# A change to a kernel

A Trainium2 kernel in raw Bass. Each change is traced through the code before it is run; then its result is given, and at the end why.

## The inputs

From the reference program:

~~~python
D_MODEL = 1024
BATCH = 1
SEQ = 256
DEPTH = 2
N_A_LAYERS = DEPTH // 2
N_B_LAYERS = DEPTH - N_A_LAYERS
D_FF = 2816
FFN_HALF = 0.5
SSM_EXPAND = 2
SSM_D_INNER = SSM_EXPAND * D_MODEL
SSM_HEAD_DIM = 64
SSM_HEADS = SSM_D_INNER // SSM_HEAD_DIM
SSM_GROUPS = 4
SSM_STATE = 128
SSM_CONV = 4
SSM_CHUNK = 256
SSM_CONV_DIM = SSM_D_INNER + 2 * SSM_GROUPS * SSM_STATE
SSM_IN_DIM = SSM_D_INNER + SSM_CONV_DIM + SSM_HEADS
ATT_HEAD_DIM = 64
ATT_HEADS = D_MODEL // ATT_HEAD_DIM
ATT_KV_HEADS = ATT_HEADS // 8
ATT_GROUP = ATT_HEADS // ATT_KV_HEADS
ATT_WINDOW = 128
ATT_BLOCK = ATT_WINDOW
REL_BUCKETS = 32
REL_MAX_DIST = ATT_WINDOW
EPS = 1e-6
DEPTH_2 = 1
CHUNK = 64
MLA_HEADS = 8
MLA_Q_RANK = 384
MLA_KV_RANK = 256
MLA_NOPE = 64
MLA_ROPE = 32
MLA_V = 64
MLA_QK = MLA_NOPE + MLA_ROPE
ROPE_THETA = 10000.0
Q_BLOCK = 128
RWKV_HEADS = 8
RWKV_HEAD = 64
RWKV_DIM = RWKV_HEADS * RWKV_HEAD
W_LORA = 64
A_LORA = 64
G_LORA = 128
LN_X_EPS = 64e-5
IN_COLS = MLA_COLS + RWKV_COLS
def setup_inputs(seed=0):
    out = dict(first_inputs(seed))
    for name, value in second_inputs(seed + 1).items():
        if name != "x":
            out[name + "_2"] = value
    return out
def setup_inputs(seed=0):
    import zlib
    import numpy as np
    out = dict(_drawn_inputs(seed))
    spreads = {}
    factors = {'ssm_conv_b': 3.432,
     'kv_norm': 2.757,
     'k_norm': 4.32,
     'attn_norm': 4.977,
     'q_norm': 4.944,
     'sinks': 4.679,
     'g_mix_2': 3.111,
     'g_cq_2': 6.339,
     'g_ckv_2': 3.778,
     'g_qnorm_2': 6.551,
     'g_knorm_2': 5.996,
     'g_attn_out_2': 29.693,
     'w2_2': 3.633,
     'a0_2': 4.321,
     'k_k_2': 25.031,
     'k_a_2': 3.288,
     'ln_x_w_2': 53.821,
     'ln_x_b_2': 56.321,
     'g_ffn_2': 23.89}
    for name, (base, spread) in spreads.items():
        noise = np.random.default_rng([zlib.crc32(name.encode()), seed]).standard_normal(out[name].shape)
        drawn = base * np.exp(spread * noise) if base else spread * noise
        out[name] = __import__('jax').numpy.asarray(drawn.astype(out[name].dtype))
    for name, factor in factors.items():
        out[name] = (out[name] * factor).astype(out[name].dtype)
    return out
~~~

## The kernel

This version passes the check below. Parts that the changes do not touch are left out, as marked.

~~~python
import math
from contextlib import ExitStack
import numpy as np
import concourse.bass as bass
from concourse import mybir
F32 = mybir.dt.float32
F32R = mybir.dt.float32r
BF16 = mybir.dt.bfloat16
I32 = mybir.dt.int32
U32 = mybir.dt.uint32
ALU = mybir.AluOpType
ACT = mybir.ActivationFunctionType
AX = mybir.AxisListType
P = 128
T = 256
TT = T // P
D = 1024
# ... lines 18 to 21 left out
NEG = -1e30
GROUPS = 4
GHEADS = 8
HD = 64
# ... lines 26 to 31 left out
QK = ROPE + NOPE
THETA = 10000.0
LN_EPS = 64e-5
RC = 4
CH = T // RC
PH = 8
TOPK = 16
NKEYS = 128
SLOTS = 4
def layout(items):
    at, out = 0, {}
    for name, n in items:
        out[name] = (at, n)
# ... lines 45 to 53 stand in the diff
def constants():
    c = np.zeros((P, N_CONSTS), np.float32)
    def put(name, a):
        at, n = CONSTS[name]
        a = np.asarray(a, np.float32).reshape(a.shape[0], n)
        c[:a.shape[0], at:at + n] = a
# ... lines 60 to 67 left out
    mask = np.stack([np.where(tok[None, :] // 64 <= (b * P + i)[:, None] // 64, 0, NEG) for b in range(TT)], 1)
    put("mla_mask", np.concatenate([mask[:, 0, 0:P], mask[:, 1, :]], 1))
    r, t = (i % CH)[:, None], np.arange(CH)[None, :]
    put("up_strict", r < t)
# ... lines 72 to 83 stand in the diff
    for j in range(half):
        rot[NOPE + half + j, NOPE + j] = -1
        rot[NOPE + j, NOPE + half + j] = 1
    put("rot", rot)
# ... lines 88 to 96 left out
    put("outside", np.tile(np.where(inside, 0, NEG), (P, 1)))
# ... lines 98 to 103 left out
VECS, N_VECS = layout([
# ... lines 105 to 111 left out
def tiles(w, width=P):
# ... lines 113 to 115 left out
KEPT = 56
AWAY = NKEYS - KEPT
ROUTE_PRE = 3 * PH
PRE = ROUTE_PRE + 8
CHUNK = 16
NCHUNKS = T // CHUNK
GROUP = 8
# ... lines 123 to 153 left out
def program(nc, io, stages=STAGES):
# ... lines 155 to 160 left out
    def use(stage, slot, i=0, nth=0):
        before = sum(RING_PLAN[r][0] * RING_PLAN[r][1][slot] for r in ring_order[:ring_order.index(stage)])
# ... lines 163 to 165 left out
        before = sum(RING_PLAN[r][0] * RING_PLAN[r][1][slot] for r in order[:order.index(stage)])
# ... lines 167 to 169 left out
    def S(name):
        if name not in sems:
            sems[name] = ctx.enter_context(nc.semaphore(name))
        return sems[name]
    def sb(name, shape, dt=F32):
        return ctx.enter_context(nc.sbuf_tensor(name, shape, dt))
    with ctx:
        con = sb("con", [P, N_CONSTS])
# ... lines 178 to 189 left out
        bank = [ctx.enter_context(nc.psum_tensor(f"bank{i}", [P, 512], F32)) for i in range(8)]
# ... lines 191 to 193 left out
        ROT = bank[4:8]
        def C(name, a=0, b=None):
            at, n = CONSTS[name]
            return con[:, at + a:at + (n if b is None else b)]
        def V(name, a=0, b=None):
            at, n = VECS[name]
# ... lines 200 to 202 left out
        def area(at, *shape):
            n = int(np.prod(shape))
            a = arena[:, at:at + n]
            if len(shape) == 2:
                a = a.rearrange("p (a b) -> p a b", a=shape[0])
            if len(shape) == 3:
                a = a.rearrange("p (a b c) -> p a b c", a=shape[0], b=shape[1])
            return a
# ... lines 211 to 216 left out
        def load(sp, slot, src, stage, i=0, nth=0):
            sp.wait_ge(freed[slot], use(stage, slot, i, nth) + 1)
            sp.dma_start(ring[slot][:, 0:src.shape[-1]], src).then_inc(full[slot], 16)
# ... lines 220 to 223 left out
        def make_hi(act, slot, stage, i, nth=0):
            act.wait_ge(full[slot], (use(stage, slot, i, nth) + 1) * 16)
            act.wait_ge(split_read[slot], use_split(stage, slot, i, nth) + 1)
            act.activation(w_hi[slot][:, :], ring[slot][:, :], ACT.Copy).then_inc(hi_made[slot], 1)
        def make_lo(dve, slot, stage, i, nth=0):
            dve.wait_ge(hi_made[slot], use_split(stage, slot, i, nth) + 1)
            dve.tensor_tensor(w_lo[slot][:, :], ring[slot][:, :], w_hi[slot][:, :].bitcast(F32),
                              ALU.subtract).then_inc(freed[slot], 1)
# ... lines 232 to 255 left out
        def split_done(eng, slot, stage, i, nth=0):
            eng.wait_ge(split_read[slot], use_split(stage, slot, i, nth) + 2)
# ... lines 258 to 262 left out
        def project_split(pe, out, slot, stage, i, nth=0):
            multiplied(pe, slot, stage, i, nth)
            for c in range(DC):
                cols = slice(c * P, (c + 1) * P)
                mm = passes(pe, out, (w_hi[slot][:, cols], w_lo[slot][:, cols]), (u_hi[:, c, :], u_lo[:, c, :]),
                            c == 0, c == DC - 1)
            return mm.then_inc(split_read[slot], 1)
# ... lines 270 to 278 left out
        def project(pe, out, slot, width=P):
# ... lines 280 to 283 left out
        def close_into(pe, left, right, last=False):
# ... lines 285 to 372 left out
        def norm_vector(dve, s):
# ... lines 374 to 384 left out
            def lo(q):
# ... lines 386 to 420 left out
        def u_split_ready(eng, stage, quarters=4):
# ... lines 422 to 509 left out
        SYNC, POOL, SCALAR, VECTOR, TENSOR = {}, {}, {}, {}, {}
# ... lines 511 to 664 left out
        def ssm_vector(dve):
# ... lines 666 to 689 left out
            def decays(i):
                for r in range(GHEADS):
                    row = acum_all[:, bass.ds(GHEADS * i + r, 1), :]
# ... lines 693 to 729 left out
                dve.tensor_tensor(cb[:, :], TP[0][:, 0:384], C("causal"), ALU.mult)
# ... lines 731 to 984 left out
        R_, K_, V_ = mixed[:, 0:4, :], mixed[:, 4:8, :], mixed[:, 8:12, :]
# ... lines 986 to 988 left out
        p_now, p_prev, p_inv = area(14472, 4, T), area(15496, 4, T), area(16520, 4, T)
# ... lines 990 to 1010 stand in the diff
            for n in range(4):
                load(sp, n, io["rwkv_in"][n, :, :], "rwkv")
            u_split_ready(sp, "rwkv")
            sp.dma_start(w_wa, io["w_wa"]).then_inc(S("lora_loaded"), 16)
            sp.dma_start(w_g, io["w_g"]).then_inc(S("lora_loaded"), 16)
            for n in range(4, 14):
                load(sp, n % 7 % 4, io["rwkv_in"][n, :, :], "rwkv", n // 7, n % 7 // 4)
        def rwkv_tensor(pe):
            pe.wait_ge(S("h_updated"), 4 * upd["rwkv"] + 1)
# ... lines 1020 to 1027 left out
            for kind in range(3):
                for p in range(4):
                    cols = slice(p * P, (p + 1) * P)
                    left, right = ((w_wa[0:HD, cols], wa_act[0:HD, :]), (w_wa[HD:P, cols], wa_act[HD:P, :]),
# ... lines 1032 to 1034 left out
                mm.then_inc(S("lora_done"), 1)
            pe.wait_ge(S("kk_squared"), 1)
            for n in range(2):
                mm = pe.matmul(bank[6 + n][:, :], C("blk64"), flat(rw_tmp)[:, n * 512:(n + 1) * 512], start=True, stop=True)
            mm.then_inc(S("head_sums"), 1)
            pe.wait_ge(S("rk_ready"), 1)
            pe.wait_ge(S("kk_rooted"), 1)
# ... lines 1042 to 1112 stand in the diff
                for b in range(2):
                    mm = pe.matmul(bank[2 * n + b][:, :], C("blk64"), flat(src)[:, b * 512:(b + 1) * 512], start=True, stop=True)
# ... lines 1115 to 1118 left out
        def rwkv_scalar(act):
            for i in range(2):
                for n in range(7):
                    split_done(act, n % 4, "rwkv", i, n // 4)
                    act.activation(raw[:, 7 * i + n, 1:1 + T], bank[n][:, 0:T], ACT.Copy).then_inc(S("rw_evicted"), 1)
# ... lines 1124 to 1129 left out
            for kind, (dst, b0) in enumerate(((log_decay, "w0"), (a_gate, "a0"))):
                act.wait_ge(S("lora_done"), kind + 1)
# ... lines 1132 to 1135 left out
            act.wait_ge(S("lora_done"), 3)
# ... lines 1137 to 1139 left out
            act.activation(rw_tmp, kk, ACT.Square).then_inc(S("kk_squared"), 1)
# ... lines 1141 to 1143 left out
            act.activation(p_inv, cum, ACT.Exp, scale=-1.0).then_inc(S("p_ready"), 1)
            act.preload_act_table_set(LOG_AND_EXP)
            act.wait_ge(S("kk_steps"), 3)
# ... lines 1147 to 1171 stand in the diff
            for b in range(2):
                ins = rstd(act, flat(rw_tmp)[:, b * 512:(b + 1) * 512], bank[2 + b][:, :], HD, stat[:, 15:16])
            ins.then_inc(S("y_rw_rooted"), 1)
        def rwkv_vector(dve):
# ... lines 1176 to 1182 left out
            for i in range(2):
                for n in range(7):
# ... lines 1185 to 1188 left out
                    dve.scalar_tensor_tensor(mixed[:, m, :], mixed[:, m, :], V("mu", m, m + 1), raw[:, m, 1:1 + T],
                                             ALU.mult, ALU.add).then_inc(S("rw_mixed"), 1)
# ... lines 1191 to 1194 left out
            by_pair(kk, K_, "k_k").then_inc(S("kk_steps"), 1)
# ... lines 1196 to 1202 left out
            dve.tensor_tensor(p_prev, cum, log_decay, ALU.subtract).then_inc(S("kk_steps"), 1)
# ... lines 1204 to 1219 left out
            dve.tensor_tensor(kk_a, kk, a_gate, ALU.mult)
            dve.wait_ge(S("head_sums"), 2)
# ... lines 1222 to 1309 stand in the diff
            by_pair(y_rw, y_rw, "lnw", ALU.add, "lnb")
            dve.drain()
# ... lines 1312 to 1331 stand in the diff
        v_pairs = area(15104, 2, TT, P)
        mo_sq, mo_root = area(15616, T), area(15872, T)
        m_stat = area(16128, 2, 3, 2)
        mix_all = area(22664, 8, T)
        blocks = (slice(0, P), slice(P, 384))
# ... lines 1337 to 1354 stand in the diff
                for c in part:
                    mm = pe.matmul(ROT[b][:, 0:T], C("ones"), lat_sq[:, c, :], start=(c == part[0]), stop=(c == part[-1]))
# ... lines 1357 to 1361 left out
            def heads(i):
                G, slot = group(i), i % 2
# ... lines 1364 to 1366 left out
                for a in range(2):
                    for c in range(3):
                        at = (3 * a + c) * QK
                        mm = pe.matmul(G[a][Q_, 0:T], ring[slot][:, at:at + QK], lat[:, c, :], start=(c == 0), stop=(c == 2))
                    pe.matmul(G[a][Q_, T:512], C("ident", 0, QK)[K2, :], lat[K2, 5, :], start=True, stop=False)
                    for c in range(2):
                        at = (6 + 2 * a + c) * QK
                        mm = pe.matmul(G[a][Q_, T:512], ring[slot][:, at:at + QK], lat[:, 3 + c, :], start=False, stop=(c == 1))
                    mm.then_inc(S("mqk_done") if a == 0 else freed[slot], 1)
                for tt in range(TT):
                    for c in range(2):
                        at = i * 2 * P + c * P
# ... lines 1379 to 1415 left out
            def output_squares(i):
                pe.wait_ge(S("mo_squared"), i + 1)
                pe.matmul(group(i)[1][:, 0:T], C("blk64"), mo_sq, start=True, stop=True).then_inc(S("mo_summed"), 1)
# ... lines 1419 to 1422 left out
            for i in range(4):
# ... lines 1424 to 1431 left out
                    turn_halves(i + 1)
                output_squares(i)
# ... lines 1434 to 1444 stand in the diff
            act.wait_ge(S("lat_out"), 6)
            act.activation(lat_sq, lat[:, 0:5, :], ACT.Square).then_inc(S("lat_steps"), 1)
# ... lines 1447 to 1449 left out
            rstd(act, lat_root[:, 1, :], ROT[1][:, 0:T], MLA_KV, stat[:, 14:15]).then_inc(S("lat_steps"), 1)
            def group(i):
                return bank[4 * (i % 2):4 * (i % 2) + 4]
            def square(i):
# ... lines 1454 to 1460 left out
                act.activation(v_pairs[:, i % 2, :, :], group(i)[2][:, 0:T].rearrange("p (a b) -> p a b", a=TT),
                               ACT.Copy).then_inc(S("mv_out"), 1)
# ... lines 1463 to 1468 left out
            for i in range(4):
# ... lines 1470 to 1477 left out
                for a in range(2):
                    act.wait_ge(S("mp_turned"), 2 * i + a + 1)
                    act.activation(m_prob_t[:, a, :], group(i)[3 - a][:, 0:384], ACT.Copy).then_inc(S("mp_out"), 1)
# ... lines 1481 to 1486 left out
        def mla_vector(dve):
# ... lines 1488 to 1502 left out
            dve.tensor_scalar(cos_t, pos_f, -1.0, None, ALU.mult)
            dve.drain()
# ... lines 1505 to 1512 stand in the diff
                ins = dve.scalar_tensor_tensor(lat[:, c, :], lat[:, c, :], gain, lat_root[:, c // 3, :], ALU.mult, ALU.mult)
            ins.then_inc(S("lat_ready"), 1)
# ... lines 1515 to 1521 left out
            def queries_keys(i):
# ... lines 1523 to 1530 left out
                for a in range(2):
# ... lines 1532 to 1535 left out
                    dve.tensor_tensor(qk_rope[Q_, a, :], qk_cos[Q_, a, :], qk_sin[Q_, a, :], ALU.add).then_inc(S("mqk_ready"), 1)
# ... lines 1537 to 1540 left out
                    dve.scalar_tensor_tensor(m_prob[:, a, :], group(i)[a][:, 0:384], QK ** -0.5, C("mla_mask"), ALU.mult, ALU.add)
# ... lines 1542 to 1558 left out
        SYNC["mla"], TENSOR["mla"], SCALAR["mla"], VECTOR["mla"] = mla_sync, mla_tensor, mla_scalar, mla_vector
# ... lines 1560 to 1575 left out
        gelu_buf = area(peer_area + 2816, 2, T)
# ... lines 1577 to 1583 stand in the diff
        def block_no(ring, i, n):
# ... lines 1585 to 1596 left out
        def peer_sync(sp):
# ... lines 1598 to 1606 left out
            def ahead(n, i):
# ... lines 1608 to 1644 left out
        def peer_tensor(pe):
# ... lines 1646 to 1650 left out
            def head(i, more=True):
                pe.wait_ge(S("pq_out"), 2 * i + 4)
                pe.wait_ge(S("score_out"), i + 1)
                for tt in range(TT):
                    for n in range(2):
                        at = (2 * tt + n) * P
# ... lines 1657 to 1781 left out
        def peer_vector(dve):
# ... lines 1783 to 1840 left out
            def gate_block(n, ring, i, src, away=None):
# ... lines 1842 to 1847 left out
                def chunks(t):
                    return t.rearrange("p e (c t) -> p (e c) t", t=CHUNK)
# ... lines 1850 to 1868 left out
                    dve.tensor_tensor(one_b[:, g, :, :], C("iota").unsqueeze(1).broadcast_to([P, TG, NKEYS]),
                                      spread(choice_t[:, 1, bass.ds(token, TG)], NKEYS), ALU.is_equal)
                    for t in range(TG):
                        ins = dve.tensor_scalar(one_a[:, g, t, :], C("iota"), choice_t[:, 0, bass.ds(token + t, 1)],
                                                choice_t[:, 2, bass.ds(token + t, 1)], ALU.is_equal, ALU.mult)
# ... lines 1874 to 1890 left out
            for g in range(AWAY // GROUP):
                dve.wait_ge(S("gates_back"), 16 * (g + 1))
                final = g == AWAY // GROUP - 1
                at = GROUP * T * (g % (KEPT // GROUP))
# ... lines 1895 to 2027 left out
        "mla_in": tiles(rope_cols), "rwkv_in": tiles(w_in2[:, 672:]),
# ... lines 2029 to 2044 left out
    io = {k[3:]: nc.dram_tensor(k, a.shape, mybir.dt.from_np(a.dtype), kind="ExternalInput").ap()
          for k, a in arrays.items()}
# ... lines 2047 to 2050 left out
~~~

## The check

Each version is built for the chip and then run in the instruction-level simulator with its race detector on. The run must end, and the outputs must be finite and agree with the reference within bounds. A version can fail by a data race, a semaphore race, a deadlock, NaN or inf, wrong values, a read of memory that it has not written, or a refusal by the build. The simulator fills memory that was never written with NaN and refuses most reads of bytes that still belong to an earlier tile.

## Change 1, to the kernel above

~~~diff
--- before.py
+++ after.py
@@ -45,9 +45,9 @@
         at += n
     return out, at
 CONSTS, N_CONSTS = layout([
-    ("ident", P), ("ones", P), ("blk64", P), ("iota", P), ("causal", 384), ("mla_mask", 384),
+    ("ident", P), ("ones", P), ("iota", P), ("blk64", P), ("causal", 384), ("mla_mask", 384),
     ("up_strict", CH), ("up_incl", CH), ("whole", CH), ("low_strict", CH),
-    ("u16", P), ("l16", P), ("u32", P), ("l32", P), ("l64", P),
+    ("u16", CH), ("l16", CH), ("u32", CH), ("l32", CH), ("l64", CH), ("eye", CH),
     ("rot", QK), ("onehot", 384), ("outside", 384), ("half", 1),
     ("inv_freq", 1), ("is_rope", 1), ("not_rope", 1),
 ])
@@ -72,12 +72,12 @@
     put("up_incl", r <= t)
     put("whole", np.ones((P, CH)))
     put("low_strict", r > t)
-    a, b = i[:, None], i[None, :]
+    put("eye", r == t)
     for n, lo in ((16, 1), (32, 16), (64, 32)):
-        level = (a // n == b // n) & ((a // lo != b // lo) if lo > 1 else True) & (a < b)
-        put(f"l{n}", level.T)
+        level = (r // n == t // n) & ((r // lo != t // lo) if lo > 1 else True)
+        put(f"l{n}", level & (r > t))
         if n < 64:
-            put(f"u{n}", level)
+            put(f"u{n}", level & (r < t))
     put("iota", np.tile(np.arange(P), (P, 1)))
     half = ROPE // 2
     rot = np.zeros((QK, QK))
@@ -990,21 +990,26 @@
         a_gate, g_gate = area(17544, 4, T), area(18568, 4, T)
         kk, kk_a = area(19592, 4, T), area(20616, 4, T)
         rw_tmp, bonus, y_rw = area(21640, 4, T), area(22664, 4, T), area(23688, 4, T)
-        rights = area(26504, 4, 3, CH)
-        alpha, rho = rights[:, :, 0, :], rights[:, :, 1, :]
-        beta = area(24712, 4, CH)
-        diag_alpha, diag_beta, diag_kappa, diag_v = (area(at, 4, P) for at in (24968, 0, 512, 1024))
-        (U, UL, A, AL, A2, AL2, A4) = (area(5200 + 512 * n, 4, P) for n in range(7))
-        (AL4, A8, AL8, N) = (area(12424 + 512 * n, 4, P) for n in range(4))
-        NL = area(25992, 4, P)
-        v_st = area(1536, 4, CH)
-        of_kappa, of_beta = area(1792, 4, 3, CH), area(2560, 4, 2, CH)
-        lk_t, rk_t, kap_st = (of_kappa[:, :, n, :] for n in range(3))
-        rb_t, bet_st = (of_beta[:, :, n, :] for n in range(2))
-        g_st, s_neg, z_st = (area(3072 + 256 * n, 4, CH) for n in range(3))
+        def pairs(at, *shape):
+            return area(at, 4, 2, int(np.prod(shape)))
+        rights = [pairs(at, 3, CH) for at in (0, 24712)]
+        beta, kappa = pairs(21640, CH), pairs(22152, CH)
+        U, UL, A, AL, A2, AL2, A4 = (pairs(5200 + 512 * n, CH) for n in range(7))
+        AL4, NL = pairs(17544, CH), pairs(18056, CH)
+        N = [pairs(at, CH) for at in (4608, 26760)]
+        of_kappa = [pairs(at, 3, CH) for at in (1536, 11912)]
+        of_beta = [pairs(at, 2, CH) for at in (3072, 13448)]
+        v_st = [pairs(at, CH) for at in (4096, 26248)]
+        z_st, g_st, s_neg = (area(27272 + 256 * n, 4, CH) for n in range(3))
         halves = (slice(0, HD), slice(HD, P))
-        def quarters(b, n=4):
-            return b[:, :].rearrange("p (a b) -> p a b", a=n)
+        lat = area(5200, 6, T)
+        LATENT = (bank[0], bank[1], bank[2], bank[3], bank[5], bank[6])
+        def third(t, n):
+            return t[:, :, :, n * CH:(n + 1) * CH]
+        def all_of(t):
+            return t.rearrange("p q c x -> p (q c) x")
+        def row(t):
+            return t.rearrange("p q c x -> p (q c x)")
         def flat(t):
             return t.rearrange("p a b -> p (a b)")
         def rwkv_sync(sp):
@@ -1042,71 +1047,137 @@
             for n in range(2):
                 mm = pe.matmul(bank[6 + n][:, :], C("blk64"), flat(bonus)[:, n * 512:(n + 1) * 512], start=True, stop=True)
             mm.then_inc(S("head_sums"), 1)
-            with pe.Fori(0, RC) as c:
-                def gram(banks, left):
-                    for p in range(4):
-                        mm = pe.matmul(bank[banks[p // 2]][:, (p % 2) * 192:(p % 2 + 1) * 192], left[:, p, :],
-                                       rights[:, p, :, :].rearrange("p a b -> p (a b)"), start=True, stop=True)
-                    mm.then_inc(S("gram_done"), 1)
-                pe.wait_ge(S("chunk_ready"), 2 * c + 1)
-                gram((2, 3), diag_beta)
-                pe.wait_ge(S("diag_ready"), c + 1)
-                pe.wait_ge(S("chunk_ready"), 2 * c + 2)
+            def tile64(b, at, *products):
+                for a in halves:
+                    for n, (left, right) in enumerate(products):
+                        width = right.shape[-1]
+                        mm = pe.matmul(bank[b][a, at:at + width], left[a, :], right[a, :],
+                                       start=(n == 0), stop=(n == len(products) - 1))
+                return mm
+            eight = [(p, cc) for p in range(4) for cc in range(2)]
+            def level(*products):
+                for b, left, right in products:
+                    for j, (p, cc) in enumerate(eight):
+                        mm = tile64(b, j * CH, (left[:, p, cc, :], right[:, p, cc, :]))
+                mm.then_inc(S("inv_done"), 1)
+            def gram_beta(G):
+                pe.wait_ge(S("chunk_ready"), 2 * G + 1)
+                for p, cc in eight:
+                    mm = tile64(p, cc * 192, (beta[:, p, cc, :], rights[G][:, p, cc, :]))
+                mm.then_inc(S("gram_done"), 1)
+            def gram_alpha(G):
+                for j, (p, cc) in enumerate(eight):
+                    mm = tile64(5, j * CH, (rights[G][:, p, cc, 0:CH], beta[:, p, cc, :]))
+                mm.then_inc(S("gram_done"), 1)
+                for j, (p, cc) in enumerate(eight):
+                    at = (2 * G + cc) * CH
+                    mm = tile64(6, j * CH, (V_[:, p, at:at + CH], rights[G][:, p, cc, 2 * CH:3 * CH]))
+                mm.then_inc(S("rows_done"), 1)
+            def gram_kappa(G, cc):
+                pe.wait_ge(S("chunk_ready"), 2 * G + 2)
                 for p in range(4):
-                    mm = pe.matmul(bank[5][:, p * CH:(p + 1) * CH], diag_alpha[:, p, :], beta[:, p, :], start=True, stop=True)
+                    mm = tile64(2 + p // 2, (p % 2) * 192, (kappa[:, p, cc, :], rights[G][:, p, cc, :]))
                 mm.then_inc(S("gram_done"), 1)
+            def state_g(c):
+                G, cc = c // 2, c % 2
+                pe.wait_ge(S("lk_ready"), c + 1)
+                pe.wait_ge(S("rows_ready"), G + 1)
+                pe.wait_ge(S("z_ready"), c + 1)
                 for p in range(4):
-                    mm = pe.matmul(bank[4][:, p * CH:(p + 1) * CH], diag_v[:, p, :], rights[:, p, 2, :], start=True, stop=True)
-                mm.then_inc(S("rows_done"), 1)
-                gram((6, 7), diag_kappa)
-                def level(*products):
-                    for b, left, right in products:
-                        for p in range(4):
-                            mm = pe.matmul(bank[b][:, p * P:(p + 1) * P], left[:, p, :], right[:, p, :], start=True, stop=True)
-                    mm.then_inc(S("inv_done"), 1)
-                pe.wait_ge(S("inv_sum"), 6 * c + 1)
-                level((0, AL, A), (1, A, AL))
-                pe.wait_ge(S("lk_ready"), c + 1)
-                pe.wait_ge(S("rows_ready"), c + 1)
-                pe.wait_ge(S("z_ready"), c + 1)
-                pe.sem_inc(S("wait_held"), 1)
-                for p in range(4):
-                    for a in halves:
-                        out = bank[4][a, 256 + p * CH:256 + (p + 1) * CH]
-                        pe.matmul(out, alpha[a, p, :], z_st[a, p, :], start=True, stop=False)
-                        mm = pe.matmul(out, lk_t[a, p, :], v_st[a, p, :], start=False, stop=True)
+                    mm = tile64(4, p * CH, (rights[G][:, p, cc, 0:CH], z_st[:, p, :]),
+                                (of_kappa[G][:, p, cc, 0:CH], v_st[G][:, p, cc, :]))
                 mm.then_inc(S("g_done"), 1)
-                pe.wait_ge(S("inv_copied"), 5 * c + 1)
-                level((2, AL2, A2), (3, A2, AL2), (5, AL2, N), (6, A2, NL))
-                pe.wait_ge(S("inv_copied"), 5 * c + 2)
-                pe.wait_ge(S("inv_sum"), 6 * c + 2)
-                level((0, AL4, A4), (1, A4, AL4), (5, AL4, N), (6, A4, NL))
-                pe.wait_ge(S("inv_copied"), 5 * c + 3)
-                pe.wait_ge(S("inv_sum"), 6 * c + 3)
-                level((5, AL8, N), (6, A8, NL))
-                pe.wait_ge(S("inv_sum"), 6 * c + 4)
-                level((0, AL, N), (1, A, NL))
-                pe.wait_ge(S("inv_copied"), 5 * c + 4)
-                level((2, NL, A2), (3, N, A4))
-                pe.wait_ge(S("inv_sum"), 6 * c + 5)
-                level((0, AL, N))
-                pe.wait_ge(S("inv_copied"), 5 * c + 5)
-                level((1, NL, A2))
-                pe.wait_ge(S("inv_sum"), 6 * c + 6)
+            def state_s(c):
+                G, cc = c // 2, c % 2
+                pe.wait_ge(S("inv_sum"), 6 * G + 6)
                 pe.wait_ge(S("g_ready"), c + 1)
                 for p in range(4):
-                    mm = pe.matmul(bank[5][:, p * CH:(p + 1) * CH], N[:, p, :], g_st[:, p, :], start=True, stop=True)
+                    mm = tile64(4, 256 + p * CH, (N[G][:, p, cc, :], g_st[:, p, :]))
                 mm.then_inc(S("s_done"), 1)
+            def state_step(c):
+                G, cc = c // 2, c % 2
                 pe.wait_ge(S("s_ready"), c + 1)
-                pe.sem_inc(S("wait_held"), 1)
-                for b, products in ((6, ((z_st, rho), (v_st, rk_t), (s_neg, rb_t))),
-                                    (7, ((kap_st, v_st), (bet_st, s_neg)))):
-                    for p in range(4):
-                        for a in halves:
-                            for n, (left, right) in enumerate(products):
-                                mm = pe.matmul(bank[b][a, p * CH:(p + 1) * CH], left[a, p, :], right[a, p, :],
-                                               start=(n == 0), stop=(n == len(products) - 1))
-                    mm.then_inc(S("step_done"), 1)
+                if c:
+                    pe.wait_ge(S("y_kept"), c)
+                for p in range(4):
+                    mm = tile64(7, 256 + p * CH, (of_kappa[G][:, p, cc, 2 * CH:3 * CH], v_st[G][:, p, cc, :]),
+                                (of_beta[G][:, p, cc, CH:2 * CH], s_neg[:, p, :]))
+                mm.then_inc(S("step_done"), 1)
+                for p in range(4):
+                    mm = tile64(7, p * CH, (z_st[:, p, :], rights[G][:, p, cc, CH:2 * CH]),
+                                (v_st[G][:, p, cc, :], of_kappa[G][:, p, cc, CH:2 * CH]),
+                                (s_neg[:, p, :], of_beta[G][:, p, cc, 0:CH]))
+                mm.then_inc(S("step_done"), 1)
+            def invert(G, between):
+                NG = N[G]
+                pe.wait_ge(S("inv_sum"), 6 * G + 1)
+                pe.wait_ge(S("rows_ready"), G + 1)
+                level((5, AL, A), (6, A, AL))
+                between(1)
+                pe.wait_ge(S("inv_copied"), 5 * G + 1)
+                pe.wait_ge(S("gram_read"), G + 1)
+                level((2, AL2, A2), (3, A2, AL2), (0, AL2, NG), (1, A2, NL))
+                between(2)
+                pe.wait_ge(S("inv_copied"), 5 * G + 2)
+                pe.wait_ge(S("inv_sum"), 6 * G + 2)
+                level((5, AL4, A4), (6, A4, AL4), (0, AL4, NG), (1, A4, NL))
+                gram_kappa(G, 0)
+                between(3)
+                pe.wait_ge(S("inv_copied"), 5 * G + 3)
+                pe.wait_ge(S("inv_sum"), 6 * G + 3)
+                level((0, AL2, NG), (1, A2, NL))
+                pe.wait_ge(S("lk_ready"), 2 * G + 1)
+                gram_kappa(G, 1)
+                between(4)
+                pe.wait_ge(S("inv_sum"), 6 * G + 4)
+                level((5, AL, NG), (6, A, NL))
+                between(5)
+                pe.wait_ge(S("inv_copied"), 5 * G + 4)
+                pe.wait_ge(S("lk_ready"), 2 * G + 2)
+                level((2, NL, A2), (3, NG, A4))
+                between(6)
+                pe.wait_ge(S("inv_sum"), 6 * G + 5)
+                level((5, AL, NG))
+                between(7)
+                pe.wait_ge(S("inv_copied"), 5 * G + 5)
+                level((6, NL, A2))
+            def ahead_of_second(k):
+                if k == 7:
+                    gram_beta(1)
+                    state_g(0)
+            def first_states(k):
+                if k == 1:
+                    state_step(0)
+                if k == 2:
+                    state_g(1)
+                if k == 3:
+                    state_s(1)
+                if k == 4:
+                    state_step(1)
+                if k == 6:
+                    state_g(2)
+            gram_beta(0)
+            gram_alpha(0)
+            invert(0, ahead_of_second)
+            pe.wait_ge(S("inv_sum"), 6)
+            gram_alpha(1)
+            state_s(0)
+            invert(1, first_states)
+            def latent(n):
+                pe.wait_ge(S("inv_sum"), 12)
+                project_split(pe, LATENT[n][:, 0:T], n % 4, "mla", 0, n // 4)
+            state_s(2)
+            latent(0)
+            state_step(2)
+            latent(1)
+            state_g(3)
+            latent(2)
+            state_s(3)
+            latent(3)
+            state_step(3)
+            latent(4)
+            latent(5)
+            pe.wait_ge(S("lat_out"), 4)
             for n in range(2):
                 pe.wait_ge(S("y_rw_ready"), n + 1)
                 src = (y_rw, rw_tmp)[n]
@@ -1147,25 +1218,43 @@
             act.activation(rw_tmp, rw_tmp, ACT.Ln)
             act.drain()
             act.activation(rw_tmp, rw_tmp, ACT.Exp, scale=-0.5).then_inc(S("kk_rooted"), 1)
-            act.wait_ge(S("diag_zeroed"), 1)
-            act.drain()
-            with act.Fori(0, RC) as c:
-                for a in halves:
-                    act.activation(diag_v[a, :, a], V_[a, :, bass.ds(c * CH, CH)], ACT.Copy)
-                act.wait_ge(S("alpha_ready"), c + 1)
-                for a in halves:
-                    ins = act.activation(diag_alpha[a, :, a], alpha[a, :, :], ACT.Copy)
-                ins.then_inc(S("diag_ready"), 1)
-                act.wait_ge(S("rows_done"), c + 1)
-                act.activation(flat(v_st), bank[4][:, 0:256], ACT.Copy).then_inc(S("rows_ready"), 1)
-                for done, pairs in ((1, ((0, A2), (1, AL2))), (2, ((2, A4), (3, AL4))), (3, ((0, A8), (1, AL8))),
-                                    (5, ((0, A2), (1, A4))), (7, ((0, A2),))):
-                    act.wait_ge(S("inv_done"), 8 * c + done)
-                    for b, dst in pairs:
-                        ins = act.activation(flat(dst), bank[b][:, :], ACT.Copy)
-                    ins.then_inc(S("inv_copied"), 1)
-            for n in range(4):
-                make_hi(act, n, "mla", 0)
+            def copies(G, done, *moves):
+                act.wait_ge(S("inv_done"), 8 * G + done)
+                for b, dst in moves:
+                    ins = act.activation(row(dst), bank[b][:, :], ACT.Copy)
+                ins.then_inc(S("inv_copied"), 1)
+            def keep_y(c):
+                act.wait_ge(S("step_done"), 2 * c + 2)
+                act.activation(y_rw[:, :, c * CH:(c + 1) * CH], bank[7][:, 0:256].rearrange("p (a b) -> p a b", a=4),
+                               ACT.Copy).then_inc(S("y_kept"), 1)
+            for G in range(2):
+                act.wait_ge(S("rows_done"), G + 1)
+                act.activation(row(v_st[G]), bank[6][:, :], ACT.Copy).then_inc(S("rows_ready"), 1)
+                copies(G, 1, (5, A2), (6, AL2))
+                if G:
+                    keep_y(0)
+                copies(G, 2, (2, A4), (3, AL4))
+                copies(G, 3, (5, A2), (6, AL2))
+                for n in range(2) if not G else ():
+                    make_hi(act, n, "mla", 0)
+                if G:
+                    keep_y(1)
+                copies(G, 5, (5, A2), (6, A4))
+                for n in range(2, 4) if not G else ():
+                    make_hi(act, n, "mla", 0)
+                copies(G, 7, (5, A2))
+            def latent(n):
+                split_done(act, n % 4, "mla", 0, n // 4)
+                act.activation(lat[:, n, :], LATENT[n][:, 0:T], ACT.Copy).then_inc(S("lat_out"), 1)
+                if n < 2:
+                    make_hi(act, n, "mla", 0, 1)
+            latent(0)
+            keep_y(2)
+            for n in range(1, 4):
+                latent(n)
+            keep_y(3)
+            for n in range(4, 6):
+                latent(n)
             act.wait_ge(S("y_centred"), 1)
             act.activation(rw_tmp, y_rw, ACT.Square).then_inc(S("y_rw_ready"), 1)
             act.wait_ge(S("y_rw_summed"), 2)
@@ -1222,88 +1311,118 @@
             for b in range(2):
                 dve.tensor_tensor(flat(bonus)[:, b * 512:(b + 1) * 512], bank[6 + b][:, :],
                                   flat(V_)[:, b * 512:(b + 1) * 512], ALU.mult)
-            for m in (U, UL):
-                dve.memset(m, 0.0)
             dve.memset(z_st, 0.0).then_inc(S("z_ready"), 1)
             dve.wait_ge(S("p_ready"), 1)
             dve.drain()
-            def over_pairs(mask, n=4):
-                return mask.unsqueeze(1).broadcast_to([mask.shape[0], n, mask.shape[1]])
-            def pairs_of(b):
-                return bank[b][:, 0:384].rearrange("p (q n t) -> p q n t", q=2, n=3)
+            def over(mask, n):
+                return mask.unsqueeze(1).broadcast_to([P, n, mask.shape[1]])
+            def gram_of(b):
+                return bank[b][:, 0:384].rearrange("p (q x) -> p q x", q=2)
+            def whole(b):
+                return bank[b][:, :].rearrange("p (j x) -> p j x", j=8)
             masks = con[:, CONSTS["up_strict"][0]:CONSTS["up_strict"][0] + 3 * CH]
-            for a in halves:
-                dve.tensor_copy(rights[a, :, 2, :], over_pairs(C("ident")[a, a]))
-            dve.wait_ge(S("diag_zeroed"), 1)
-            dve.drain()
-            with dve.Fori(0, RC) as c:
-                now = bass.ds(c * CH, CH)
-                dve.tensor_tensor(alpha, p_prev[:, :, now], kk[:, :, now], ALU.mult).then_inc(S("alpha_ready"), 1)
-                dve.tensor_tensor(rho, p_now[:, :, now], R_[:, :, now], ALU.mult)
-                for left, x in ((diag_beta, kk_a), (diag_kappa, K_)):
-                    for a in halves:
-                        ins = dve.tensor_tensor(left[a, :, a], p_inv[a, :, now], x[a, :, now], ALU.mult)
-                    if left is diag_beta:
-                        ins.then_inc(S("chunk_ready"), 1)
-                dve.tensor_tensor(beta, p_inv[:, :, now], kk_a[:, :, now], ALU.mult).then_inc(S("chunk_ready"), 1)
-                dve.wait_ge(S("gram_done"), 3 * c + 1)
-                for a in halves:
-                    for b in range(2):
-                        dve.tensor_tensor(U[a, 2 * b:2 * b + 2, a], pairs_of(2 + b)[a, :, 0, :],
-                                          over_pairs(C("up_strict")[a, :], 2), ALU.mult)
-                dve.wait_ge(S("gram_done"), 3 * c + 2)
-                for a in halves:
-                    dve.tensor_tensor(UL[a, :, a], quarters(bank[5], 8)[a, 0:4, :], over_pairs(C("low_strict")[a, :]), ALU.mult)
-                dve.drain()
-                dve.tensor_tensor(A, U, over_pairs(C("u16")), ALU.mult)
-                dve.tensor_tensor(AL, UL, over_pairs(C("l16")), ALU.mult)
-                dve.drain()
-                dve.tensor_tensor(N, over_pairs(C("ident")), A, ALU.subtract)
-                dve.tensor_tensor(NL, over_pairs(C("ident")), AL, ALU.subtract).then_inc(S("inv_sum"), 1)
+            def prepare(G):
+                now = slice(2 * G * CH, 2 * (G + 1) * CH)
+                def chunks(t):
+                    return t[:, :, now].rearrange("p q (c x) -> p q c x", c=2)
+                dve.tensor_copy(all_of(third(rights[G], 2)), over(C("eye"), 8))
+                dve.tensor_tensor(third(rights[G], 0), chunks(p_prev), chunks(kk), ALU.mult)
+                dve.tensor_tensor(third(rights[G], 1), chunks(p_now), chunks(R_), ALU.mult)
+                dve.tensor_tensor(beta, chunks(p_inv), chunks(kk_a), ALU.mult).then_inc(S("chunk_ready"), 1)
+                dve.tensor_tensor(kappa, chunks(p_inv), chunks(K_), ALU.mult).then_inc(S("chunk_ready"), 1)
+            def grams(G):
+                NG = N[G]
+                dve.wait_ge(S("gram_done"), 4 * G + 1)
+                for b in range(4):
+                    dve.tensor_tensor(A[:, b, :, :], gram_of(b)[:, :, 0:CH], over(C("u16"), 2), ALU.mult)
+                dve.wait_ge(S("gram_done"), 4 * G + 2)
+                dve.tensor_tensor(all_of(AL), whole(5), over(C("l16"), 8), ALU.mult)
+                dve.tensor_tensor(all_of(UL), whole(5), over(C("low_strict"), 8), ALU.mult)
+                dve.drain()
+                dve.tensor_tensor(all_of(NG), over(C("eye"), 8), all_of(A), ALU.subtract)
+                dve.tensor_tensor(all_of(NL), over(C("eye"), 8), all_of(AL), ALU.subtract).then_inc(S("inv_sum"), 1)
+            def rest_of_grams(G):
+                for b in range(4):
+                    dve.tensor_tensor(U[:, b, :, :], gram_of(b)[:, :, 0:CH], over(C("up_strict"), 2), ALU.mult)
+                    ins = dve.tensor_tensor(of_beta[G][:, b, :, :], gram_of(b)[:, :, CH:3 * CH],
+                                            over(masks[:, CH:3 * CH], 2), ALU.mult)
+                ins.then_inc(S("gram_read"), 1)
+            def kappas(G, cc):
+                dve.wait_ge(S("gram_done"), 4 * G + 3 + cc)
                 for b in range(2):
-                    dve.tensor_tensor(of_beta[:, 2 * b:2 * b + 2, :, :].rearrange("p q n t -> p q (n t)"),
-                                      pairs_of(2 + b)[:, :, 1:3, :].rearrange("p q n t -> p q (n t)"),
-                                      over_pairs(masks[:, CH:3 * CH], 2), ALU.mult)
-                dve.wait_ge(S("gram_done"), 3 * c + 3)
-                for b in range(2):
-                    ins = dve.tensor_tensor(of_kappa[:, 2 * b:2 * b + 2, :, :].rearrange("p q n t -> p q (n t)"),
-                                            pairs_of(6 + b).rearrange("p q n t -> p q (n t)"), over_pairs(masks, 2), ALU.mult)
+                    ins = dve.tensor_tensor(of_kappa[G][:, 2 * b:2 * b + 2, cc, :], gram_of(2 + b), over(masks, 2), ALU.mult)
                 ins.then_inc(S("lk_ready"), 1)
-                def add(done, op, *pairs):
-                    dve.wait_ge(S("inv_done"), 8 * c + done)
-                    for m, b in pairs:
-                        ins = dve.tensor_tensor(m, m, quarters(bank[b]), op)
-                    return ins
-                add(2, ALU.add, (N, 5), (NL, 6)).then_inc(S("inv_sum"), 1)
+            def add(G, done, op, *moves):
+                dve.wait_ge(S("inv_done"), 8 * G + done)
+                for m, b in moves:
+                    ins = dve.tensor_tensor(all_of(m), all_of(m), whole(b), op)
+                return ins
+            def mask_level(n):
+                if n < 64:
+                    dve.tensor_tensor(all_of(A), all_of(U), over(C(f"u{n}"), 8), ALU.mult)
+                return dve.tensor_tensor(all_of(AL), all_of(UL), over(C(f"l{n}"), 8), ALU.mult)
+            def state_g(c):
                 dve.wait_ge(S("g_done"), c + 1)
-                dve.tensor_copy(flat(g_st), bank[4][:, 256:512]).then_inc(S("g_ready"), 1)
-                add(3, ALU.add, (N, 5), (NL, 6)).then_inc(S("inv_sum"), 1)
-                dve.tensor_tensor(A, U, over_pairs(C("u32")), ALU.mult)
-                dve.tensor_tensor(AL, UL, over_pairs(C("l32")), ALU.mult)
-                add(4, ALU.add, (N, 5), (NL, 6)).then_inc(S("inv_sum"), 1)
-                add(6, ALU.subtract, (N, 2), (NL, 3))
-                dve.tensor_tensor(AL, UL, over_pairs(C("l64")), ALU.mult).then_inc(S("inv_sum"), 1)
-                add(8, ALU.subtract, (N, 1)).then_inc(S("inv_sum"), 1)
+                dve.tensor_copy(flat(g_st), bank[4][:, 0:256]).then_inc(S("g_ready"), 1)
+            def state_s(c):
                 dve.wait_ge(S("s_done"), c + 1)
-                dve.tensor_scalar(flat(s_neg), bank[5][:, 0:256], -1.0, None, ALU.mult).then_inc(S("s_ready"), 1)
-                dve.wait_ge(S("step_done"), 2 * c + 1)
-                dve.tensor_copy(y_rw[:, :, now], bank[6][:, 0:256].rearrange("p (a b) -> p a b", a=4))
+                dve.tensor_scalar(flat(s_neg), bank[4][:, 256:512], -1.0, None, ALU.mult).then_inc(S("s_ready"), 1)
+            def state_z(c):
                 dve.wait_ge(S("step_done"), 2 * c + 2)
-                dve.tensor_tensor(flat(z_st), flat(z_st), bank[7][:, 0:256], ALU.add)
-                dve.drain()
-                end = p_now[:, :, bass.ds(c * CH + CH - 1, 1)]
+                dve.tensor_tensor(flat(z_st), flat(z_st), bank[7][:, 256:512], ALU.add)
+                dve.drain()
+                end = p_now[:, :, c * CH + CH - 1:c * CH + CH]
                 dve.tensor_tensor(z_st, z_st, end.broadcast_to([P, 4, CH]), ALU.mult).then_inc(S("z_ready"), 1)
-            dve.drain()
-            dve.sem_inc(S("y_rw_ready"), 1)
+            prepare(0)
+            grams(0)
+            rest_of_grams(0)
+            add(0, 2, ALU.add, (N[0], 0), (NL, 1)).then_inc(S("inv_sum"), 1)
+            add(0, 3, ALU.add, (N[0], 0), (NL, 1)).then_inc(S("inv_sum"), 1)
+            mask_level(32)
+            kappas(0, 0)
+            add(0, 4, ALU.add, (N[0], 0), (NL, 1)).then_inc(S("inv_sum"), 1)
+            kappas(0, 1)
+            prepare(1)
+            add(0, 6, ALU.subtract, (N[0], 2), (NL, 3))
+            mask_level(64).then_inc(S("inv_sum"), 1)
+            state_g(0)
+            add(0, 8, ALU.subtract, (N[0], 6)).then_inc(S("inv_sum"), 1)
+            grams(1)
+            state_s(0)
+            rest_of_grams(1)
+            state_z(0)
+            add(1, 2, ALU.add, (N[1], 0), (NL, 1)).then_inc(S("inv_sum"), 1)
+            state_g(1)
+            add(1, 3, ALU.add, (N[1], 0), (NL, 1)).then_inc(S("inv_sum"), 1)
+            state_s(1)
+            mask_level(32)
+            kappas(1, 0)
+            add(1, 4, ALU.add, (N[1], 0), (NL, 1)).then_inc(S("inv_sum"), 1)
+            state_z(1)
+            kappas(1, 1)
             for n in range(2):
                 make_lo(dve, n, "mla", 0)
+            add(1, 6, ALU.subtract, (N[1], 2), (NL, 3))
+            mask_level(64).then_inc(S("inv_sum"), 1)
+            state_g(2)
+            add(1, 8, ALU.subtract, (N[1], 6)).then_inc(S("inv_sum"), 1)
+            state_s(2)
+            make_lo(dve, 2, "mla", 0)
+            state_z(2)
+            make_lo(dve, 3, "mla", 0)
+            state_g(3)
+            make_lo(dve, 0, "mla", 0, 1)
+            state_s(3)
+            make_lo(dve, 1, "mla", 0, 1)
+            state_z(3)
+            dve.wait_ge(S("y_kept"), 4)
+            dve.drain()
+            dve.sem_inc(S("y_rw_ready"), 1)
             dve.wait_ge(S("y_rw_summed"), 1)
             for b in range(2):
                 part = flat(y_rw)[:, b * 512:(b + 1) * 512]
                 ins = dve.scalar_tensor_tensor(part, bank[b][:, :], -1.0 / HD, part, ALU.mult, ALU.add)
             ins.then_inc(S("y_centred"), 1)
-            for n in range(2, 4):
-                make_lo(dve, n, "mla", 0)
             dve.wait_ge(S("y_rw_rooted"), 1)
             dve.tensor_tensor(y_rw, y_rw, rw_tmp, ALU.mult)
             dve.drain()
@@ -1312,20 +1431,13 @@
             dve.tensor_tensor(y_rw, y_rw, bonus, ALU.add)
             dve.drain()
             dve.tensor_tensor(y_rw, y_rw, g_gate, ALU.mult).then_inc(S("y_rw_ready"), 1)
-        def rwkv_pool(pool):
-            pool.wait_ge(S("lora_done"), 3)
-            for m in (diag_alpha, diag_beta, diag_kappa):
-                pool.memset(m, 0.0)
-            pool.memset(diag_v, 0.0).then_inc(S("diag_zeroed"), 1)
-        POOL["rwkv"] = rwkv_pool
         SYNC["rwkv"], TENSOR["rwkv"], SCALAR["rwkv"], VECTOR["rwkv"] = rwkv_sync, rwkv_tensor, rwkv_scalar, rwkv_vector
         Q_, K2 = slice(0, QK), slice(NOPE, QK)
         uv_all = area(0, 4 * 2 * P)
         pos_i, pos_f = area(1024, T), area(1280, T)
         turns, cos_t, sin_t = area(1536, T), area(2048, T), area(2304, T)
-        lat = area(4096, 6, T)
-        lat_sq = area(5632, 5, T)
-        lat_root = area(6912, 2, T)
+        lat_sq = area(6736, 5, T)
+        lat_root = area(8016, 2, T)
         qk_sq, qk_root, qk_norm = (area(7424 + 1024 * n, 2, 512) for n in range(3))
         qk_cos, qk_sin, qk_rope = (area(10496 + 1024 * n, 2, 512) for n in range(3))
         m_prob, m_prob_t = area(13568, 2, 384), area(14336, 2, 384)
@@ -1337,18 +1449,14 @@
         def mla_sync(sp):
             for n in range(4):
                 load(sp, n, io["mla_in"][n, :, :], "mla")
-            sp.wait_ge(S("y_rw_ready"), 1)
+            for n in range(4, 6):
+                load(sp, n % 4, io["mla_in"][n, :, :], "mla", 0, n // 4)
+            sp.wait_ge(S("z_ready"), 4)
             sp.dma_start(uv_all.rearrange("p (i n) -> p i n", i=4), io["mla_uv"].rearrange("i p n -> p i n")).then_inc(S("mla_loaded"), 16)
             sp.dma_start(pos_i.bitcast(I32), io["positions"].broadcast_to([P, T])).then_inc(S("mla_loaded"), 16)
-            for n in range(4, 6):
-                load(sp, n % 4, io["mla_in"][n, :, :], "mla", 0, n // 4)
             for i in range(4):
                 load(sp, i % 2, io["mla_u"][i, :, :], "mla_heads", i // 2)
         def mla_tensor(pe):
-            for n in range(6):
-                if n >= 4:
-                    pe.wait_ge(S("lat_out"), n - 3)
-                project_split(pe, ROT[n % 4][:, 0:T], n % 4, "mla", 0, n // 4)
             pe.wait_ge(S("lat_out"), 6)
             pe.wait_ge(S("lat_steps"), 2)
             for b, part in enumerate((range(0, 3), range(3, 5))):
@@ -1434,11 +1542,6 @@
                 if more:
                     scores(i + 1)
         def mla_scalar(act):
-            for n in range(6):
-                split_done(act, n % 4, "mla", 0, n // 4)
-                act.activation(lat[:, n, :], ROT[n % 4][:, 0:T], ACT.Copy).then_inc(S("lat_out"), 1)
-                if n < 2:
-                    make_hi(act, n, "mla", 0, 1)
             act.wait_ge(S("angles_ready"), 1)
             act.activation(sin_t[Q_, :], sin_t[Q_, :], ACT.Sin)
             act.activation(cos_t[Q_, :], cos_t[Q_, :], ACT.Sin).then_inc(S("lat_steps"), 1)
@@ -1505,8 +1608,6 @@
             dve.tensor_tensor(cos_t, cos_t, pos_f, ALU.min)
             dve.drain()
             dve.tensor_scalar(cos_t, cos_t, C("half"), None, ALU.add).then_inc(S("angles_ready"), 1)
-            for n in range(2):
-                make_lo(dve, n, "mla", 0, 1)
             dve.wait_ge(S("lat_steps"), 3)
             for c in range(5):
                 gain = V("g_cq", c, c + 1) if c < 3 else V("g_ckv", c - 3, c - 2)
@@ -1577,7 +1678,7 @@
         gated_buf = area(peer_area + 3328, 2, T)
         pre_gelu = area(peer_area + 4864, PRE, T)
         bodies_b = RING_PLAN["peer_b"][0]
-        staged = [con[:, CONSTS["causal"][0] + s * AWAY * CHUNK:CONSTS["causal"][0] + (s + 1) * AWAY * CHUNK].rearrange(
+        staged = [con[:, CONSTS["blk64"][0] + s * AWAY * CHUNK:CONSTS["blk64"][0] + (s + 1) * AWAY * CHUNK].rearrange(
             "p (e t) -> p e t", t=CHUNK) for s in range(2)]
         gate_dram = nc.dram_tensor("gate_dram", (NCHUNKS, P, AWAY * CHUNK), F32, kind="Internal").ap()
         AHEAD = RING_PLAN["gate_u"][0]
~~~

### Trace

1. Hunks in order.
 - CONSTS: `iota` moves ahead of `blk64`; the five level masks go from 128 to 64 columns; `eye` is added.
 - constants(): masks rebuilt from `r` and `t`.
 - Areas: two chunk groups G; paired buffers; `lat` at 5200; `LATENT` banks 0,1,2,3,5,6.
 - rwkv_tensor: loop unrolled into gram, invert, state and latent calls on banks 0 to 7.
 - rwkv_scalar: `copies`, `keep_y`, `latent`, `make_hi`.
 - rwkv_vector: `prepare`, `grams`, `add`, `state_*`, `make_lo`.
 - Pool stage removed. `lat_sq`, `lat_root` moved. mla_sync waits on `z_ready`. mla projections leave the mla functions. `staged` starts at `blk64`.

2. Constants. From `blk64`, the columns are 128+384+384+256+384+96+384+384 = 2400, plus a few. `staged` takes 2*72*16 = 2304, so it fits. From `causal` only about 2275 remain, which explains the new base. `iota`, read by `peer_vector`, is now below the base. `blk64` is last seen in mla's `output_squares`; whether the omitted peer lines read it is not printed. `up_strict`, `up_incl`, `whole` are still adjacent for `masks`. l64 becomes r//32 != t//32 with r>t, which is right for a 64-row block.

3. Areas. Each pair buffer is 4*2*64 = 512 columns per `CH` block.
 - rights[0] 0-1536, of_kappa[0] 1536-3072, of_beta[0] 3072-4096, v_st[0] 4096-4608, N[0] 4608-5120.
 - U to A4 5200-8784. of_kappa[1] 11912-13448, of_beta[1] up to 14472, where `p_now` starts.
 - AL4 and NL fill 17544-18568, exactly `a_gate`, whose printed read is `kk_a`, earlier on DVE. beta and kappa fill `rw_tmp`.
 - rights[1] 24712-26248, v_st[1] to 26760, N[1] to 27272, z/g/s to 28040.

 No two live ones overlap. The arena's length and the places of `raw` and `mixed` are left out, so the new top at 28040 (formerly 27272) cannot be confirmed. Constants shrink by 256 columns.

4. First chunk group on PE. `gram_beta(0)` waits `chunk_ready` 1; the increment sits on beta, after all of rights[0]. It fills bank p, columns 0-384. `gram_alpha` fills bank 5 (512 columns) and bank 6 the transposed V. `gram_of(b)` reads [128,2,192], so `A[:, b, :, :]` is pair b. Each half's group closes before the next start flag, so clearing the bits of its bank and quadrants loses no open sum.

5. Inversion banks.
 - Level 1 (banks 5,6): waits `inv_sum` 1 (bank 5 read) and `rows_ready` 1 (bank 6 read).
 - Level 2 (2,3,0,1): `gram_read` 1.
 - Level 3 (5,6,0,1): `inv_copied` 2 and `inv_sum` 2.
 - `gram_kappa(0,0)` on 2,3 follows the ACT copies of A4 and AL4.
 - Level 4 (0,1): `inv_sum` 3. `gram_kappa(0,1)`: `lk_ready` 1.
 - Level 5 (5,6): the ACT copies were waited for at `inv_copied` 3.
 - Level 6 (2,3): `lk_ready` 2. Level 7 (5): `inv_copied` 4. Level 8 (6): `inv_sum` 5 follows level 6, and bank 6 was copied at `inv_copied` 4.

 A2 and AL2 now hold the eighth powers: copied after `inv_done` 3, when level 2 has finished reading them. The signs and pairs match the removed sequence.

6. Does DVE read its own results without a fence? N from one `add` feeds the next, but PE waits that `inv_sum` before producing the `inv_done` the next add awaits. U reaches `mask_level(32)` through `gram_read`, level 2 and `inv_done` 2. A and AL reach NG and NL behind `dve.drain()`.

7. Second group. `gram_beta(1)` overwrites banks 0-3 in between(7), after `inv_sum` 5, which follows DVE's reads of 0,1 (add 4) and 2,3 (add 6). beta and kappa are rewritten by `prepare(1)` after `kappas(0, 1)` waited `gram_done` 4. `gram_alpha(1)` on 5 and 6 waits `inv_copied` 5 and `inv_sum` 6. Gram counts are 5,6,7,8, matching `4 * G + 3 + cc`.

8. States. Bank 4 holds g at 0:256 and s at 256:512. PE's s write waits `g_ready`; the next g write waits `z_ready` c+1, which follows DVE's s read. g_st, s_neg and z_st are overwritten only after `s_done` or `step_done` 2c+2; the latter matters because the y product also reads z_st.

9. Bank 7 has two readers. `keep_y(c)` on ACT and `state_z(c)` on DVE both wait `step_done` 2c+2, then read columns 0:256 and 256:512. Nothing orders the two reads. The Trainium skill's PSUM page counts read against read by two engines on one bank and quadrant as a collision on silicon. The bytes are disjoint and neither read changes memory, so no data race in the ordinary sense follows; whether the simulator's detector counts two reads is not shown. PE's next write to bank 7 is held by `y_kept` c, and by `s_ready`, which follows `state_z`. This stays open as a risk.

10. Deadlock, G=1. DVE after add(0,8): grams(1) needs `gram_done` 6; PE issues it after `inv_sum` 6. state_s(0): PE's state_s follows. state_z(0) needs step_done 2: PE reaches state_step(0) after level 1, whose waits (`inv_sum` 7, `rows_ready` 2) are met. add(1,2): level 2 needs `inv_copied` 6, `gram_read` 2, both earlier. ACT's keep_y(0) precedes copies(1,2), and step 0 precedes level 2. Middle: state_step(1) needs `y_kept` 1 and `s_ready` 2; kappas(1,0) gives `lk_ready` 3 first. keep_y(1) comes before copies(1,5), and PE issues step 1 before level 5. End: `inv_copied` 10 and `inv_sum` 12 arrive.

11. Latents. latent(0) needs make_lo(0), issued before add(1,6). state_z(2) needs step_done 6, after latent(0). Slots 0 and 1 reload once make_lo frees them, and these loads stand before SP's `z_ready` wait. ACT latent(0) then makes hi for the reload, and DVE's make_lo(0, nth 1) comes after state_g(3). keep_y(2) sits after latent(0), keep_y(3) after latent(3), as PE issues them. latent(4) finds `freed`. No cycle.

 Banks: `inv_sum` 12 covers 0,1,2,3,6; bank 5's copy is `inv_copied` 10. The y sums on 0-3 wait `lat_out` 4. ROT banks 4 and 5 come after `lat_out` 6.

12. Early DMA over rights[0]. `uv_all` and `pos_i` write 0-1280. `z_ready` is 1 from the memset, so 4 means state_z(2), which waited step_done 6: PE has finished chunks 0, 1 and 2. rights[0] serves only 0 and 1. Ordered.

13. mla moves. lat 5200-6736 replaces U, UL, A, dead at `inv_sum` 12. lat_sq 6736-8016 and lat_root 8016-8528 now overlap qk_sq and qk_root. The last lat_root read carries `lat_ready`, and qk_sq follows head products of the scaled latents; the waiting line ahead of `heads` is left out. The removed Pool block's `diag_zeroed` waits are gone with it.

14. Weighing. No broken count, cycle, unwritten read or unordered write was found. Open are the unprinted arena length and the paired reads of bank 7. The riskiest new access, the DMA over rights[0], is closed by `sp.wait_ge(S("z_ready"), 4)`. The forecast is a pass; if not, a bank 7 conflict would come first.

Verdict before the run: it passes the check (chance of passing: 69 in 100).

### Result

The version failed with a data race.

~~~text
PsumBankConflict: PSUM bank conflict (core 0): Activation READ(bank7) and the earlier DVE READ(bank7) both use PSUM bank 7, partitions 0-31, and nothing orders them: the earlier instruction is DVE instruction #1286 and engine Activation is only synchronized with DVE instructions through #1277.
Prior Instruction I-4858 : DVE TensorTensor wait:S[step_done]>=2 out=[dt.float32@arena_set+27272:[[28064, 128], [1, 256]]] in=[dt.float32@arena_set+27272:[[28064, 128], [1, 256]], dt.float32@bank7_set+256:[[512, 128], [1, 256]]] op=AluOpType.add 
Current Instruction I-2304 : ACT Activation wait:S[step_done]>=2 out=[dt.float32@arena_set+23688:[[28064, 128], [256, 4], [1, 64]]] in=[dt.float32@bank7_set:[[512, 128], [1, 256]], 0, 1, 0] func=ActivationFunctionType.Copy  update:S[y_kept]++1
~~~

## Trying a fix

Step 9 of the trace found it: `keep_y(0)` on Activation (I-2304) and `state_z(0)` on DVE (I-4858) both wait `step_done` 2 and read bank 7. A repair must separate their banks; bank 4, read by DVE alone during the steps, can take the `z_st` update.

~~~diff
--- before.py
+++ after.py
@@ -1101,5 +1101,5 @@
                     pe.wait_ge(S("y_kept"), c)
                 for p in range(4):
-                    mm = tile64(7, 256 + p * CH, (of_kappa[G][:, p, cc, 2 * CH:3 * CH], v_st[G][:, p, cc, :]),
+                    mm = tile64(4, p * CH, (of_kappa[G][:, p, cc, 2 * CH:3 * CH], v_st[G][:, p, cc, :]),
                                 (of_beta[G][:, p, cc, CH:2 * CH], s_neg[:, p, :]))
                 mm.then_inc(S("step_done"), 1)
@@ -1370,5 +1370,5 @@
             def state_z(c):
                 dve.wait_ge(S("step_done"), 2 * c + 2)
-                dve.tensor_tensor(flat(z_st), flat(z_st), bank[7][:, 256:512], ALU.add)
+                dve.tensor_tensor(flat(z_st), flat(z_st), bank[4][:, 0:256], ALU.add)
                 dve.drain()
                 end = p_now[:, :, c * CH + CH - 1:c * CH + CH]
~~~

Bank 7 then has only the y product and Activation as its users in the steps. In bank 4 the update overwrites g after `g_ready` and follows the read of s through `s_ready`; the next g waits for `z_ready`. No count or area changes, and no printed read pair shares another bank unordered. The risk left is a later fault that the first hid, such as the unprinted users of `blk64` or the moved mla areas. Chance of passing: 77 in 100.

The patched version passed the check.

The passing run confirms that the collision was the only fault the check found, and that the two edits together cure it; the patched version was not run on a chip. Separate banks were not the only repair, as "must" had it: a semaphore wait of one reader on the other would also order the pair, and no run tested that. The two edits add no wait and keep the change's overlap. The `y_kept` wait still stands before the `z_st` product, which no longer writes bank 7; only the y product there needs it, so it could move between the two loops. That move was not run either.

## Why change 1 failed

The deciding rule is in the message and in the Trainium skill's PSUM page: two engines that access one bank and quadrant at the same time collide, reads against reads and disjoint columns included, so something must order them. In the kernel before the change DVE did both reads, in order, and from two banks, 6 and 7.

A chip is exposed too: the page measured overlapping ScalarE and VectorE reads raising `PSUM_COLLISION` with mostly wrong data. This kernel's overlap there is not run.

The trace in hindsight. Step 9 found the exact pair and said "Nothing orders the two reads", then discounted it: "so no data race in the ordinary sense follows". It had cited the page's rule for silicon, but weighed the pair for the check by disjoint bytes and unchanged memory, which do not clear a PSUM pair.

Step 14 then left it as an open risk and forecast a pass, although the missing order is certain from the code; it also named the DMA over `rights[0]`, which is ordered, as the riskiest access.

Step 3 left the arena's length open; the message's row of 28064 columns now shows that the top at 28040 fits. Step 8 holds, and the patch rests on it: g and s in bank 4 are read by DVE before PE writes the `z_st` update there.

To carry over. When a change moves a PSUM access to another engine or another bank, check every pair of accesses by different engines to one bank and quadrant for an ordering chain, reads against reads and disjoint columns included. A semaphore value that releases both readers orders neither.
